# A change to a kernel

A Trainium2 kernel in raw Bass. Each change is traced through the code before it is run; then its result is given, and at the end why.

## The inputs

From the reference program:

~~~python
D_MODEL = 1024
BATCH = 1
SEQ = 512
DEPTH = 1
DEC_BATCH = 8
DEC_SEQ = 4
PAST_LEN = 4096
PAGE_SIZE = 128
MLSTM_WIDTH = D_MODEL // 2
MLSTM_HEADS = 4
MLSTM_DK = MLSTM_WIDTH // MLSTM_HEADS
MLSTM_DV = MLSTM_WIDTH // MLSTM_HEADS
CONV_WIDTH = D_MODEL - MLSTM_WIDTH
CONV_KERNEL = 31
CONV_GROUPS = 8
MIX_WIDTH = MLSTM_WIDTH + CONV_WIDTH
CHUNK = 64
IN_COLS = 4 * MLSTM_WIDTH + 2 * MLSTM_HEADS + 2 * CONV_WIDTH
PEER_HEADS = 8
N_KEYS = 128
N_EXPERTS = N_KEYS * N_KEYS
PEER_TOPK = 16
PEER_KEY_DIM = 256
PEER_HALF = PEER_KEY_DIM // 2
PEER_BLOCK = 256
EPS = 1e-6
kernel_name = 'hymba_mlstm_conformer_peer_step'
_drawn_inputs = setup_inputs
def setup_inputs(seed: int = 0) -> dict:
    key = jax.random.key(seed)
    ks = jax.random.split(key, 24)
    f32 = jnp.float32
    nrm = lambda k, s: jax.random.normal(k, s, dtype=f32)
    x_prompt = nrm(ks[0], (BATCH, SEQ, D_MODEL))
    x_sample = nrm(ks[1], (DEC_BATCH, DEC_SEQ, D_MODEL))
    state_C = 0.1 * nrm(ks[2], (DEPTH, DEC_BATCH, MLSTM_HEADS, MLSTM_DK, MLSTM_DV))
    state_n = 0.5 * nrm(ks[3], (DEPTH, DEC_BATCH, MLSTM_HEADS, MLSTM_DK))
    state_m = nrm(ks[4], (DEPTH, DEC_BATCH, MLSTM_HEADS))
    state_conv = 0.5 * nrm(ks[5], (DEPTH, DEC_BATCH, CONV_KERNEL - 1, CONV_WIDTH))
    norm_mix = 1.0 + 0.02 * nrm(ks[6], (DEPTH, D_MODEL))
    w_in = nrm(ks[7], (DEPTH, D_MODEL, IN_COLS)) * D_MODEL ** -0.5
    b_i = 0.1 * nrm(ks[8], (DEPTH, MLSTM_HEADS))
    b_f = 3.0 + 0.5 * nrm(ks[9], (DEPTH, MLSTM_HEADS))
    b_gates = jnp.concatenate([b_i, b_f], axis=-1)
    w_dw = nrm(ks[10], (DEPTH, CONV_KERNEL, CONV_WIDTH)) * CONV_KERNEL ** -0.5
    b_dw = 0.02 * nrm(ks[11], (DEPTH, CONV_WIDTH))
    gn_gain = 1.0 + 0.02 * nrm(ks[12], (DEPTH, CONV_WIDTH))
    gn_bias = 0.02 * nrm(ks[13], (DEPTH, CONV_WIDTH))
    w_out = nrm(ks[14], (DEPTH, MIX_WIDTH, D_MODEL)) * MIX_WIDTH ** -0.5
    norm_ffn = 1.0 + 0.02 * nrm(ks[15], (DEPTH, D_MODEL))
    w_query = nrm(ks[16], (DEPTH, D_MODEL, PEER_HEADS * PEER_KEY_DIM)) * D_MODEL ** -0.5
    keys1 = nrm(ks[17], (DEPTH, PEER_HEADS, N_KEYS, PEER_HALF)) * PEER_HALF ** -0.5
    keys2 = nrm(ks[18], (DEPTH, PEER_HEADS, N_KEYS, PEER_HALF)) * PEER_HALF ** -0.5
    u_experts = nrm(ks[19], (DEPTH, N_EXPERTS, D_MODEL)) * D_MODEL ** -0.5
    v_experts = 0.1 * nrm(ks[20], (DEPTH, N_EXPERTS, D_MODEL))
    norm_final = 1.0 + 0.02 * nrm(ks[21], (D_MODEL,))
    return {'x_prompt': x_prompt, 'x_sample': x_sample,
            'state_C': state_C, 'state_n': state_n, 'state_m': state_m, 'state_conv': state_conv,
            'norm_mix': norm_mix, 'w_in': w_in, 'b_gates': b_gates, 'w_dw': w_dw, 'b_dw': b_dw,
            'gn_gain': gn_gain, 'gn_bias': gn_bias, 'w_out': w_out, 'norm_ffn': norm_ffn,
            'w_query': w_query, 'keys1': keys1, 'keys2': keys2, 'u_experts': u_experts,
            'v_experts': v_experts, 'norm_final': norm_final}
def setup_inputs(seed=0):
    import zlib
    import numpy as np
    out = dict(_drawn_inputs(seed))
    spreads = {}
    factors = {'b_dw': 3.539, 'gn_gain': 5.921, 'gn_bias': 7.27, 'norm_ffn': 8.0, 'norm_final': 2.741}
    for name, (base, spread) in spreads.items():
        noise = np.random.default_rng([zlib.crc32(name.encode()), seed]).standard_normal(out[name].shape)
        drawn = base * np.exp(spread * noise) if base else spread * noise
        out[name] = __import__('jax').numpy.asarray(drawn.astype(out[name].dtype))
    for name, factor in factors.items():
        out[name] = (out[name] * factor).astype(out[name].dtype)
    return out
~~~

## The kernel

This version passes the check below. Parts that the changes do not touch are left out, as marked.

~~~python
import concourse.bass as bass
from concourse import mybir
from contextlib import ExitStack
D = 1024
KC = D // 128
SEQ, NB, NT = 512, 8, 4
NS = NB * NT
H = 4
CC = 4
TAPS = 31
HIST = TAPS - 1
QC = 16
# ... lines 13 to 24 left out
GROUPS = [(1,), (2, 3, 4, 0)]
COL = [384, 0, 0, 128, 256]
WIDTH = [128, 384 + NS]
PROMPT_W = [128, 384]
MAX_W, MAX_P = 384 + NS, 384
# ... lines 30 to 52 left out
KINDS_IN = [("g", c) if h == 0 else ("a", c) for c in range(CC) for h in range(2)] + \
           [(kind, c) for kind in "kqov" for c in range(H)]
KINDS = [[KINDS_IN[i] for i in FIRST_IN], KINDS_IN]
# ... lines 56 to 62 stand in the diff
TOTAL = sum(N_PICK)
N_PART = TOTAL // PART
LEAD = 44
# ... lines 66 to 72 left out
def plan_gathers():
    plan, u = [], 0
    for n in range(0, TOTAL, 4):
        while u < min(TOTAL, n + LEAD) and not (u in LATE_PICKS and n < u):
            plan.append(("u", u))
# ... lines 78 to 91 left out
        times, before = taken.get(slot, (0, None))
# ... lines 93 to 100 left out
def order_of_banks():
    jobs = []
    def inputs(g):
        jobs.extend(("xT", t, half) for t in GROUPS[g] for half in range(2))
    def project(g, lo, hi):
        jobs.extend(("in", g, i) for i in range(lo, hi))
    def outputs(g):
        if g == 0:
            jobs.extend([("out", 0, 0), ("out", 0, 1), ("x2T", 1, 0), ("x2T", 1, 1)])
        else:
            jobs.extend(("out", g, j) for j in range(N_OUT))
            jobs.extend(("x2T", t, half) for t in GROUPS[g][1:] for half in range(2))
        for head in HEADS[g]:
            jobs.extend((kind, g, c) for kind in ("query", "score") for c in (2 * head, 2 * head + 1))
    inputs(0)
    project(0, 0, 4)
    jobs += [("gates", 0), ("gffn",)]
    project(0, 4, 16)
    jobs += [("mean", "first", 0), ("cols", 1)]
    project(0, 16, 18)
    jobs.append(("kTr", 1))
# ... lines 122 to 130 stand in the diff
    inputs(1)
    jobs.append(("gates", 1))
    project(1, 0, 12)
    jobs.append(("conv", 1, 0))
    project(1, 12, 14)
    jobs.append(("conv", 1, 1))
    project(1, 14, 16)
    jobs.append(("cols", 2))
    project(1, 16, 18)
    jobs += [("conv", 1, 2), ("kTr", 2), ("state", 2)]
    project(1, 18, 20)
    jobs += [("mean", "rest", 0), ("conv", 1, 3), ("mean", "rest", 1)]
    project(1, 20, 21)
    jobs.append(("mean", "rest", 2))
    project(1, 21, 22)
    jobs += [("mean", "rest", 3), ("var", "rest", 0)]
    project(1, 22, 23)
    jobs.append(("var", "rest", 1))
    project(1, 23, 24)
    jobs += [("var", "rest", 2), ("dens", 2), ("var", "rest", 3), ("hT", 2)]
    jobs.extend(("early", j) for j in range(6))
    jobs.append(("mean", "sample", 0))
    jobs.extend(("early", j) for j in range(6, N_OUT))
    jobs += [("var", "sample", 0), ("x2T", 2, 0), ("x2T", 2, 1)]
    early(0)
    jobs.append(("cols", 3))
    early(1)
    jobs += [("kTr", 3), ("state", 3), ("dens", 3)]
    early(2)
    jobs += [("hT", 3), ("cols", 4)]
    early(3)
    jobs += [("kTr", 4), ("state", 4), ("dens", 4), ("hT", 4), ("cols", 0), ("kTr", 0), ("state", 0), ("dens", 0), ("hT", 0)]
    outputs(1)
    return {name: n for n, name in enumerate(jobs)}
# ... lines 165 to 167 left out
NORMS = {"first": (0, slice(0, 128), [(0, slice(0, 2)), (1, slice(2, 4))]),
         "rest": (1, slice(0, MAX_P), [(2, slice(0, 1)), (3, slice(1, 2)), (4, slice(2, 3)), (5, slice(3, 4))]),
# ... lines 170 to 205 left out
    def done(self, but=0):
        if self.n - but > 0:
            self.engine.wait_ge(self.sem, self.n - but)
def build(nc, a, o):
# ... lines 210 to 212 left out
    with ExitStack() as ctx:
# ... lines 214 to 230 left out
        actT = view(actT_flat, 0, k=KC, n=MAX_W)
# ... lines 232 to 234 left out
        region = sb("region", [128, 4 * H * MAX_W])
# ... lines 236 to 269 left out
        scratch = sb("scratch", [128, 2432])
# ... lines 271 to 300 left out
        ident = sb("ident", [128, 128])
# ... lines 302 to 315 left out
        gffn = sb("gain_ffn", [128, KC])
# ... lines 317 to 319 left out
        wdw = sb("w_dw", [128, CC, TAPS])
        bdw = sb("b_dw", [128, CC])
# ... lines 322 to 348 left out
        ld_keys, ld_state, ld_gain, ld_gain_y = sem("ld_keys"), sem("ld_state"), sem("ld_gain"), sem("ld_gain_y")
# ... lines 350 to 353 left out
        pp_full, pp_free = sem("pp_full"), [sem(f"pp_free{i}") for i in range(2)]
# ... lines 355 to 374 left out
        s_act, s_dve, s_pool = sem("s_act"), sem("s_dve"), sem("s_pool")
        N_CONST, C_IDENT = 23, 2
        def filled(eng, job):
            eng.wait_ge(pp_full, J[job] + 1)
        def evacuated(eng, job):
            eng.wait_ge(pp_free[J[job] % 2], J[job] // 2 + 1)
        def bank(job):
            return pp[J[job] % 2]
        def free(job):
            return pp_free[J[job] % 2]
# ... lines 385 to 421 left out
        def _(sp):
# ... lines 423 to 442 left out
            sp.dma_start(keys_flat[:, :], a["keys_T"].rearrange("p c k -> p (c k)")).then_inc(ld_keys, 16)
# ... lines 444 to 493 left out
        def _(pool):
# ... lines 495 to 499 left out
            step(pool.memset(ident[:, :], 0.0))
# ... lines 501 to 503 left out
            const(pool.affine_select(out=ident[:, :], in_=ident[:, :], compare_op=ALU.not_equal, fill=1.0,
# ... lines 505 to 550 left out
            pool.wait_ge(ld_wg, 16)
            for at in range(2):
                pool.tensor_copy(wg[:, :, 32 * at:32 * at + H], wg_in[:, :, H * at:H * at + H]).then_inc(wg_spread, 1)
# ... lines 554 to 559 stand in the diff
                if j == 0:
                    step(pool.tensor_scalar(out, win, wdw[:, POOL_CHUNK, 0:1], bdw[:, POOL_CHUNK:POOL_CHUNK + 1], ALU.mult, ALU.add))
                    continue
                if j > 2:
                    step.done(but=1)
                step(pool.tensor_scalar(products[j % 2], win, wdw[:, POOL_CHUNK, j:j + 1], None, ALU.mult))
                step.done()
                ins = pool.tensor_tensor(out, out, products[j % 2], ALU.add)
                if j < POOL_TAPS - 1:
# ... lines 569 to 574 left out
            for kind, n in PLAN:
# ... lines 576 to 585 left out
                if (kind, n) == ("u", WIDER_AT):
                    filled(pool, ("score", 1, LAST_SCORE))
                    pool.wait_ge(out_c, 16 * H)
                if before is None and s < N_OUT:
                    filled(pool, ("out", 0, s // 4))
                if before is None and s == X_SLOT:
                    pool.wait_ge(v_done, 4)
                if before is None and s == W_SLOT:
                    filled(pool, ("query", 0, QC - 1))
# ... lines 595 to 607 left out
        def _(pe):
            done, points = [0], [-1]
            def job(name):
                n = J[name]
                if n >= 2:
                    pe.wait_ge(pp_free[n % 2], n // 2)
                return pp[n % 2]
# ... lines 615 to 617 left out
            def transposes(name, rows, block_of, count, us):
                p = job(name)
                for i in range(count):
                    ins = pe.transpose(p[:, i * 128:i * 128 + rows], block_of(i), ident[0:rows, 0:rows])
# ... lines 622 to 624 left out
                pe.wait_ge(w_land[w_place(n)], 16 * w_times[n])
                return w_slot[w_place(n)]
            def by_columns(name, n, width, lo=0):
# ... lines 628 to 635 stand in the diff
            def by_rows(name, n, tiles):
                w = weights(n)
                p = job(name)
                for i, t in enumerate(tiles):
                    for k in range(KC):
                        ins = pe.matmul(p[0:ROWS[t], i * 128:(i + 1) * 128], actT[:, k, cols_of(t)], w[:, k, :],
# ... lines 642 to 644 left out
            def inputs(g):
# ... lines 646 to 656 left out
                for t in GROUPS[g]:
                    for half in range(2):
                        evacuated(pe, ("xT", t, half))
                if g:
                    gate_columns(g)
            def gate_columns(g):
# ... lines 663 to 665 left out
                for k in range(KC):
                    ins = pe.matmul(p[0:36, 0:WIDTH[g]], wg[:, k, :], actT[:, k, 0:WIDTH[g]], start=(k == 0), stop=(k == KC - 1))
                ins.then_inc(pp_full, 1)
                keep()
            def project_in(g, lo, hi):
                for i in range(lo, hi):
                    n = g * N_W + i
                    if KINDS[g][i][0] == "v":
                        by_rows(("in", g, i), n, GROUPS[g])
                    else:
                        by_columns(("in", g, i), n, WIDTH[g])
            def by_group(kind, unit, i):
                g, cols, steps = NORMS[unit]
                count, chunks = steps[i]
                src = cv[g] if kind == "mean" else ct[g]
                if kind == "var":
                    pe.wait_ge(squared, count + 1)
                elif g == 0:
                    pe.wait_ge(conv_done, 2 * i + 1)
                elif unit == "sample":
                    pe.wait_ge(conv_s_done, 1)
                else:
                    for c in range(chunks.start, chunks.stop):
                        evacuated(pe, ("conv", g, c))
                p = job((kind, unit, i))
                p = p[:, :].rearrange("p (c n) -> p c n", c=chunks.stop - chunks.start)
                for c in range(chunks.start, chunks.stop):
                    ins = pe.matmul(p[:, c - chunks.start, 0:cols.stop - cols.start], halves[:, :], src[:, c, cols], start=True, stop=True)
                ins.then_inc(pp_full, 1)
                keep()
# ... lines 696 to 706 left out
            def scores_in_chunk(t):
# ... lines 708 to 713 left out
                for kind, k in enumerate((1, 3, 4, 5)):
                    pe.transpose(p[0:rows, 4 * kind:4 * kind + 4], R[:, k, 0:rows], ident[0:4, 0:4])
# ... lines 716 to 720 left out
                for i in range(12, 16):
                    evacuated(pe, ("in", g, i))
# ... lines 723 to 741 left out
            def keys_by_rows(t):
                g = group_of(t)
                p = job(("kTr", t))
                for i in range(8, 12):
                    evacuated(pe, ("in", g, i))
                for h in range(H):
                    ins = pe.transpose(p[0:ROWS[t], h * 128:(h + 1) * 128], kT[g][:, h, cols_of(t)], ident[:, :])
                ins.then_inc(pp_full, 1)
                keep()
            def within_chunk(t):
# ... lines 752 to 754 left out
                for i in range(N_IN):
                    if KINDS[g][i][0] == "v":
                        evacuated(pe, ("in", g, i))
# ... lines 758 to 761 left out
                p = job(("dens", t))
# ... lines 763 to 768 left out
                evacuated(pe, ("kTr", t))
# ... lines 770 to 778 left out
                    keep()
            def heads_back(t):
                rows = ROWS[t]
                pe.wait_ge(hs_ready, MO[t] + 1)
# ... lines 783 to 795 stand in the diff
                                ins = pe.matmul(p[i][:, j * 128:(j + 1) * 128], actT[:, k, 0:128], w[:, k, :],
                                                start=(j == 0 and k == 0), stop=(k == KC - 1), skip_group_check=True)
                        if ks[0]:
                            ins.then_inc(pp_full, 1)
# ... lines 800 to 821 left out
            def turned(g, tiles):
                for j in (N_OUT - 2, N_OUT - 1):
                    if g:
                        evacuated(pe, ("early", j) if tiles == (2,) else ("out", 1, j))
                for t in tiles:
                    if t == 0:
                        pe.wait_ge(diag_ready, DIAG_ORDER.index("residual") + 1)
                    for half in range(2):
                        if g == 0:
                            evacuated(pe, ("out", 0, half))
                        blocks = [slice((4 * half + i) * 128, (4 * half + i + 1) * 128) for i in range(4)]
                        if t:
                            transposes(("x2T", t, half), 128, lambda i: x[:, t, blocks[i]], 4, 1.0)
                            continue
                        p = job(("x2T", 0, half))
                        for i in range(4):
# ... lines 838 to 847 stand in the diff
                for c in (2 * head, 2 * head + 1):
                    at = N_IN + N_OUT + c if g == 0 else Q_1 + (c - 2 * EARLY) % QC
                    by_columns(("query", g, c), at, WIDTH[g], lo)
# ... lines 851 to 858 stand in the diff
                        ins = pe.matmul(p[low:low + rows, COL[t]:COL[t] + 128], qry[g][:, c % 2, cols_of(t)],
                                        keys[:, c, :], start=True, stop=True)
                    ins.then_inc(pp_full, 1)
                    keep()
            def early_head(head):
                for c in (2 * head, 2 * head + 1):
                    by_columns(("query", 2, c), EARLY_Q + c, 128)
                for c in (2 * head, 2 * head + 1):
                    p = job(("score", 2, c))
                    evacuated(pe, ("query", 2, c))
                    pe.matmul(p[:, 0:128], qry_2[:, c % 2, :], keys[:, c, :], start=True, stop=True).then_inc(pp_full, 1)
                    keep()
            def experts(upto):
                for n in range(4 * done[0], 4 * upto, 4):
# ... lines 873 to 876 left out
                    if n == FIRST[t]:
# ... lines 878 to 882 left out
                        for half in range(2):
                            pe.matmul(total[0:rows, half * 512:(half + 1) * 512], (perm if t else ident)[0:rows, 0:rows],
# ... lines 885 to 902 left out
            for i in range(14):
                pe.matmul(A1[:, 0:128], ident[:, :], ident[:, :], start=True, stop=True)
            inputs(0)
            project_in(0, 0, 4)
            gate_columns(0)
            pe.wait_ge(consts, N_CONST)
            p = job(("gffn",))
            pe.wait_ge(ld_gffn, 16)
            pe.transpose(p[:, 0:KC], gffn_rows, ident[0:KC, 0:KC]).then_inc(pp_full, 1)
            project_in(0, 4, 16)
            by_group("mean", "first", 0)
            scores_in_chunk(1)
            project_in(0, 16, 18)
            keys_by_rows(1)
            project_in(0, 18, 20)
# ... lines 918 to 927 stand in the diff
                query_head(0, head)
            inputs(1)
            project_in(1, 0, 12)
            conv(0)
            project_in(1, 12, 14)
            conv(1)
            project_in(1, 14, 16)
            scores_in_chunk(2)
            project_in(1, 16, 18)
# ... lines 937 to 939 left out
            project_in(1, 18, 20)
            by_group("mean", "rest", 0)
            conv(3)
            by_group("mean", "rest", 1)
            project_in(1, 20, 21)
            by_group("mean", "rest", 2)
            project_in(1, 21, 22)
            by_group("mean", "rest", 3)
            by_group("var", "rest", 0)
            project_in(1, 22, 23)
            by_group("var", "rest", 1)
            project_in(1, 23, 24)
            by_group("var", "rest", 2)
            within_chunk(2)
            by_group("var", "rest", 3)
# ... lines 955 to 957 left out
            by_group("mean", "sample", 0)
            for j in range(6, N_OUT):
                output_early(j)
            by_group("var", "sample", 0)
# ... lines 962 to 989 left out
        def _(dve):
# ... lines 991 to 993 left out
            def bc(ap, axis, shape):
                return ap.unsqueeze(axis).broadcast_to(shape)
# ... lines 996 to 1014 left out
            def gates(p):
# ... lines 1016 to 1027 left out
                if t == 0:
                    shape = [128, PART, NS]
                    dve.tensor_tensor(spots, bc(z[:, :], 2, shape), bc(fold[:, :], 1, shape), ALU.mult).then_inc(z_ready, 1)
# ... lines 1031 to 1071 left out
            def conv(chunks, between):
                n = PROMPT_W[0]
                for j in range(TAPS):
                    if j in between:
                        between[j]()
                    for c in chunks:
                        out = cv[0][:, c, 0:n]
                        win = up[:, c, j:j + n]
                        if j == 0:
                            step(dve.tensor_scalar(out, win, wdw[:, c, 0:1], bdw[:, c:c + 1], ALU.mult, ALU.add))
                        else:
                            step.done(but=len(chunks) - 1)
                            step(dve.scalar_tensor_tensor(out=out, in0=win, scalar=wdw[:, c, j:j + 1], in1=out,
                                                          op0=ALU.mult, op1=ALU.add))
# ... lines 1086 to 1092 left out
            def root1(t):
# ... lines 1094 to 1100 left out
                dve.tensor_scalar(diag[0:rows, DIAG[t]:DIAG[t] + rows], ident[0:rows, 0:rows], rstd[0:rows, 0, t:t + 1], None,
                                  ALU.mult).then_inc(diag_ready, 1)
            def gate_rows(g):
                n = WIDTH[g]
                evacuated(dve, ("gates", g))
# ... lines 1106 to 1115 left out
            def gated(g, run):
                n = PROMPT_W[g]
                last = 2 * run.stop - 1
                evacuated(dve, ("in", g, last))
                evacuated(dve, ("in", g, last - 1))
                if g == 1:
                    dve.tensor_tensor(us[:, run, :, HIST:], us[:, run, :, HIST:],
                                      ct[g][:, run, MAX_P:MAX_W].rearrange("p c (b t) -> p c b t", t=NT),
                                      ALU.mult).then_inc(us_ready, 1)
                dve.tensor_tensor(up[:, run, HIST:HIST + n], up[:, run, HIST:HIST + n], ct[g][:, run, 0:n],
# ... lines 1126 to 1132 stand in the diff
                        step(dve.tensor_scalar(rest, win, wdw[:, c, j:j + 1], None, ALU.mult))
                    else:
# ... lines 1135 to 1141 stand in the diff
            def convolutions(between):
                gated(0, RUNS[0])
                dve.wait_ge(ld_conv, 16 * 4)
# ... lines 1145 to 1149 left out
            def taps(c):
                if c == 0:
                    dve.wait_ge(w_spread, 1)
                else:
                    filled(dve, ("conv", 1, c - 1))
                shape = [128, SHIFTS * TAP_GROUPS, 32]
                dve.tensor_tensor(taps_4, bc(fold[:, :], 1, shape), bc(w_4[:, c, :, :].rearrange("p i g -> p (i g)"), 2, shape),
                                  ALU.mult).then_inc(taps_made, 1)
                keep()
            def conv_sample(t):
# ... lines 1160 to 1164 left out
                step(dve.tensor_tensor(taps_s, us[:, :, :, t:t + TAPS], bc(wdw[:, :, :], 2, [128, CC, NB, TAPS]), ALU.mult))
                step.done()
                step(dve.tensor_reduce(out[:, :, :, t], taps_s, AX.X, ALU.add))
                if t == NT - 1:
                    step.done()
                    all_ = cv[1][:, :, MAX_P:MAX_W]
                    dve.tensor_tensor(all_, all_, bc(bdw[:, :], 2, [128, CC, NS]), ALU.add).then_inc(conv_s_done, 1)
                keep()
            def centre(unit, only=None):
                g, cols_, steps = NORMS[unit]
                n = cols_.stop - cols_.start
                for i, (_, chunks) in enumerate(steps):
                    if only not in (None, i):
                        continue
                    job = ("mean", unit, i)
                    filled(dve, job)
                    p = bank(job)[:, :].rearrange("p (c n) -> p c n", c=chunks.stop - chunks.start)
# ... lines 1182 to 1184 left out
                    dve.nop(nofuse=True).then_inc(free(job), 1)
                    keep()
            def scale(unit, only=None):
                g, cols_, steps = NORMS[unit]
                for i, (_, chunks) in enumerate(steps):
                    if only not in (None, i):
                        continue
                    evacuated(dve, ("var", unit, i))
# ... lines 1193 to 1197 left out
            def rows_of(t):
# ... lines 1199 to 1203 left out
                step(dve.tensor_tensor_scan(b, keepS[:, :] if sample else ones[0:4, :].broadcast_to([4, rows]), rowsIF[:, 1, span], 0.0,
                                            ALU.mult, ALU.add))
# ... lines 1206 to 1208 left out
                if sample:
# ... lines 1210 to 1212 left out
                    first = bt(gx)[:, :, 0:1]
                    step(dve.tensor_tensor(first, first, m0[:, :].unsqueeze(2), ALU.max))
                    step.done()
                    step(dve.tensor_tensor_scan(M, dropS[:, :], gx, NEG, ALU.add, ALU.max))
# ... lines 1217 to 1221 left out
                    carried = bc(m0[:, :], 2, [4, NB, NT])
# ... lines 1223 to 1237 left out
            def exponents(t):
# ... lines 1239 to 1245 left out
                dve.nop(nofuse=True).then_inc(free(job), 1)
# ... lines 1247 to 1251 left out
            def keys_weighted(t):
# ... lines 1253 to 1255 left out
                dve.tensor_tensor(kw[0:rows, :, :], bank(job)[0:rows, :].rearrange("p (h e) -> p h e", h=H),
                                  bc(cols[0:rows, 3, :], 2, [rows, H, 128]), ALU.mult).then_inc(free(job), 1)
# ... lines 1258 to 1264 left out
            def carried(t):
# ... lines 1266 to 1268 left out
                dve.tensor_tensor(num[0:rows, :, :], bank(job)[0:rows, :].rearrange("p (h e) -> p h e", h=H),
                                  bc(cols[0:rows, 1, :], 2, [rows, H, 128]), ALU.mult).then_inc(free(job), 1)
                keep()
            def normalise(t):
                rows = ROWS[t]
                full = [rows, H, 128]
                wi = cols[0:rows, 1, :]
                inner = pA[0:rows, :].rearrange("p (h e) -> p h e", h=H)
                ns = nsm[:, :, :].rearrange("p h b -> p (h b)")
                job = ("dens", t)
                p = bank(job)
                filled(dve, job)
                if t == 1:
                    step(dve.tensor_copy(npr[:, :], p[:, DN:DN + H]))
                elif t == 0:
                    step(dve.tensor_tensor(ns, ns, decS[:, :], ALU.mult))
                    step(dve.tensor_tensor(dtmp[0:rows, :, :], p[0:rows, DB:DB + H * NB].rearrange("p (h b) -> p h b", h=H),
                                           bc(bmask[:, :], 1, [rows, H, NB]), ALU.mult))
                    step.done()
                    step(dve.tensor_tensor(ns, ns, p[:, DN:DN + H * NB], ALU.add))
                    step(dve.tensor_reduce(den[0:rows, :], dtmp[0:rows, :, :], AX.X, ALU.add))
                    step.done()
                    step(dve.tensor_tensor(den[0:rows, :], den[0:rows, :], wi, ALU.mult))
                else:
                    step(dve.tensor_tensor(npr[:, :], npr[:, :], dec[:, :], ALU.mult))
                    step(dve.tensor_tensor(den[:, :], p[:, DB:DB + H], wi, ALU.mult))
                    step.done()
                    step(dve.tensor_tensor(npr[:, :], npr[:, :], p[:, DN:DN + H], ALU.add))
                if t == 1:
                    step(dve.tensor_copy(den[:, :], p[:, DA:DA + H]))
                else:
                    step.done()
                    step(dve.tensor_tensor(den[0:rows, :], den[0:rows, :], p[0:rows, DA:DA + H], ALU.add))
                step.done()
                dve.nop(nofuse=True).then_inc(free(job), 1)
                step(dve.scalar_tensor_tensor(out=den[0:rows, :], in0=den[0:rows, :], scalar=-1.0, in1=den[0:rows, :],
                                              op0=ALU.mult, op1=ALU.max))
                dve.wait_ge(att_a, MO[t] + 1)
                if t != 1:
                    evacuated(dve, ("state", t))
                    step(dve.tensor_tensor(num[0:rows, :, :], num[0:rows, :, :], inner, ALU.add))
                step.done()
                step(dve.tensor_tensor(den[0:rows, :], den[0:rows, :], cols[0:rows, 2, :], ALU.max))
                step.done()
                step(dve.reciprocal(den[0:rows, :], den[0:rows, :]))
                step.done()
                dve.tensor_tensor(num[0:rows, :, :], inner if t == 1 else num[0:rows, :, :], bc(den[0:rows, :], 2, full),
                                  ALU.mult).then_inc(hs_ready, 1)
                keep()
            def new_state(t):
# ... lines 1319 to 1337 left out
                dve.nop(nofuse=True).then_inc(free(job), 1)
                dve.nop(nofuse=True).then_inc(att_done, 1)
                keep()
            def sample_state(unit):
# ... lines 1342 to 1345 left out
                dve.tensor_tensor(part, part, (A1 if half else A0)[:, :], ALU.add).then_inc(cs_added, 1)
                keep()
            def residual(g, j):
# ... lines 1349 to 1358 left out
                ins.then_inc(free(job), 1)
                keep()
            def residual_early(j):
# ... lines 1362 to 1364 left out
                dve.tensor_tensor(x[:, 2, span], x[:, 2, span], bank(job)[:, 0:128], ALU.add).then_inc(free(job), 1)
# ... lines 1366 to 1393 left out
            def pairs(table, q, nq):
                for i, ni, j, nj, at in table:
                    dst = cands[:, q, at:at + ni * nj]
                    if ni == 1:
                        step(dve.tensor_tensor(dst, both[:, q, 0, i:i + 1].broadcast_to([128, nq, nj]), both[:, q, 1, j:j + nj], ALU.add))
                    elif nj == 1:
                        step(dve.tensor_tensor(dst, both[:, q, 0, i:i + ni], both[:, q, 1, j:j + 1].broadcast_to([128, nq, ni]), ALU.add))
                    else:
                        shape = [128, nq, ni, nj]
                        step(dve.tensor_tensor(dst.rearrange("p h (i j) -> p h i j", i=ni),
                                               both[:, q, 0, i:i + ni].unsqueeze(3).broadcast_to(shape),
                                               both[:, q, 1, j:j + nj].unsqueeze(2).broadcast_to(shape), ALU.add))
            def tag(hs, n, width):
                shape = [128, n, width]
                step(dve.scalar_tensor_tensor(out=tagged[:, hs, 0:width], in0=bc(iota[:, 0:width], 1, shape), scalar=float(1 << TAG_BITS),
                                              in1=ceid[:, hs, 0:width], op0=ALU.mult, op1=ALU.add))
            def differ(found, h, k, width):
                shape = [128, k.stop - k.start, width]
                step(dve.tensor_tensor(found, bc(tagged[:, h, 0:width], 1, shape), bc(pos.bitcast(u32)[:, h, k], 2, shape), ALU.bitwise_xor))
# ... lines 1413 to 1443 left out
            def experts_of(t, part, heads):
                found = hit
                p = parts_before(t) + part
                if p >= LATE_PARTS:
                    evacuated(dve, ("score", 1, LAST_SCORE))
# ... lines 1449 to 1463 left out
            def first_eight():
                s = [score_of(1, c) for c in range(2)]
                topu = topi.bitcast(u32)
                posu = pos.bitcast(u32)
                q = slice(0, 4, 2)
                step(dve.memset(cands[:, 0, TOPK // 2:TOPK], LOW))
# ... lines 1470 to 1478 stand in the diff
                        dve.tensor_copy(topf[:, 0:2, k], topu[:, 0:2, k]).then_inc(scores_read, 1)
                        dve.wait_ge(scores_read, 1)
                    else:
# ... lines 1482 to 1491 left out
                    step(dve.tensor_tensor(sub[:, 0, k], best[:, 0, k], best[:, 0, 0:1].broadcast_to([128, 8]), ALU.subtract))
                    step.done()
                def experts_at(k, width):
                    found = hit[:, k, 0:width].bitcast(u32)
                    differ(found, 0, k, width)
                    dve.tensor_reduce(idx[:, k], found, AX.X, ALU.min).then_inc(picked, 1)
                near, far = slice(0, 8), slice(8, 16)
                lists_of(near)
                pairs(PAIRS_NEAR, q, 2)
                step.done()
                tag(slice(0, 1), 1, FAR)
                yield
# ... lines 1504 to 1538 left out
            filled(dve, ("xT", 1, 1))
            dve.tensor_tensor(actT[:, 4:8, 0:128], bank(("xT", 1, 1))[:, :].rearrange("p (k n) -> p k n", k=4),
                              bc(gmix[:, 4:8], 2, [128, 4, 128]), ALU.mult).then_inc(free(("xT", 1, 1)), 1)
            dve.wait_ge(consts, N_CONST)
            def heads_of_first():
                keys_weighted(1)
                weighted(1)
            convolutions([{3: lambda: gate_rows(0), 20: lambda: gated(0, RUNS[1]), 26: lambda: rows_after(0)},
# ... lines 1547 to 1560 stand in the diff
            sum_of_squares(1, 1, region[:, 5120:6144])
            dve.wait_ge(sumsq2, 1)
            dve.reciprocal(rstd[:, 1, 1:2], ss[:, 1, 1:2]).then_inc(rstd2, 1)
# ... lines 1564 to 1585 left out
            centre("rest", 0)
            taps(3)
            centre("rest", 1)
            centre("rest", 2)
            centre("rest", 3)
            scale("rest", 0)
            scale("rest", 1)
            normalise(2)
            scale("rest", 2)
            scale("rest", 3)
# ... lines 1596 to 1614 left out
            normalise(3)
# ... lines 1616 to 1622 left out
            normalise(4)
# ... lines 1624 to 1628 left out
            normalise(0)
# ... lines 1630 to 1636 left out
            dve.tensor_scalar(diag[0:NS, DIAG[0]:DIAG[0] + NS], ident[0:NS, 0:NS], rstd[0:NS, 1, 0:1], None, ALU.mult).then_inc(diag_ready, 1)
# ... lines 1638 to 1647 left out
        def _(act):
# ... lines 1649 to 1678 left out
            def spread_T(name, t, half, gains):
                rows = ROWS[t]
                job = (name, t, half)
                filled(act, job)
                for i in range(4):
                    k = 4 * half + i
                    ins = A(actT[:, k, cols_of(t)], bank(job)[:, i * 128:i * 128 + rows], ACT.Copy, scale=gains[:, k:k + 1])
                ins.then_inc(free(job), 1)
                keep()
# ... lines 1688 to 1693 left out
            def gate_rows(g):
# ... lines 1695 to 1700 left out
                A(rowsIF[:, 1, 0:n], bank(job)[32:32 + H, 0:n], ACT.Identity, bias=bf[:, :]).then_inc(free(job), 1)
# ... lines 1702 to 1709 left out
            def input_chunk(g, i):
# ... lines 1711 to 1740 left out
                ins.then_inc(free(job), 1)
# ... lines 1742 to 1778 left out
            def conv_out(c):
# ... lines 1780 to 1782 left out
                A(cv[1][:, c, 0:MAX_P], bank(job)[:, 0:MAX_P], ACT.Identity, bias=bdw[:, c:c + 1]).then_inc(free(job), 1)
# ... lines 1784 to 1793 left out
            def deviations(unit, only=None):
                g, cols_, steps = NORMS[unit]
                n = cols_.stop - cols_.start
                for i, (_, chunks) in enumerate(steps):
# ... lines 1798 to 1802 left out
                    A(ct[g][:, chunks, cols_], p[:, :, 0:n], ACT.Sqrt, bias=eps[:, :]).then_inc(free(job), 1)
# ... lines 1804 to 1847 left out
            def query_head(g, head):
                n = WIDTH[g]
                lo = 128 if g and head < EARLY else 0
                tiles = GROUPS[g][1:] if lo else GROUPS[g]
                for c in (2 * head, 2 * head + 1):
                    job = ("query", g, c)
                    filled(act, job)
                    A(qry[g][:, c % 2, lo:n], bank(job)[:, lo:n], ACT.Copy).then_inc(free(job), 1)
# ... lines 1856 to 1860 left out
                for c in (2 * head, 2 * head + 1):
                    job = ("score", g, c)
                    filled(act, job)
                    for t in tiles:
                        if t == 0:
                            part = slice(c // 4 * NS, (c // 4 + 1) * NS)
                            ins = A(score_of(0, c % 4)[part], bank(job)[part, COL[0]:COL[0] + 128], ACT.Copy)
                        else:
                            ins = A(score_of(t, c), bank(job)[:, cols_of(t)], ACT.Copy, scale=rstd[:, 1, t:t + 1])
                        if t != tiles[-1]:
                            step(ins)
                    ins.then_inc(free(job), 1)
                    keep()
            def early_head(head):
                for c in (2 * head, 2 * head + 1):
                    job = ("query", 2, c)
                    filled(act, job)
                    A(qry_2[:, c % 2, :], bank(job)[:, 0:128], ACT.Copy).then_inc(free(job), 1)
# ... lines 1879 to 1881 left out
                for c in (2 * head, 2 * head + 1):
                    job = ("score", 2, c)
                    filled(act, job)
                    A(score_of(2, c), bank(job)[:, 0:128], ACT.Copy, scale=rstd[:, 1, 2:3]).then_inc(free(job), 1)
# ... lines 1886 to 1904 left out
            def project_in(g, lo, hi):
                for i in range(lo, hi):
                    input_chunk(g, i)
            act.wait_ge(consts, 1)
            step(A(scratch[:, 0:1], eps[:, :], ACT.Sqrt))
# ... lines 1910 to 1913 left out
            A(diag[:, DIAG[1]:DIAG[1] + 128], ident[:, :], ACT.Copy, scale=rstd[:, 0, 1:2]).then_inc(diag_ready, 1)
            act.wait_ge(ld_gmix, 16)
            inputs(0)
            project_in(0, 0, 4)
            gate_rows(0)
            filled(act, ("gffn",))
            A(gffn[:, :], bank(("gffn",))[:, 0:KC], ACT.Copy).then_inc(free(("gffn",)), 1)
            project_in(0, 4, 8)
            log_rows(0)
            project_in(0, 8, 12)
            exp_rows(1)
            project_in(0, 12, 16)
            squares("first", 0)
            project_in(0, 16, 18)
# ... lines 1928 to 1940 stand in the diff
                query_head(0, head)
                if head == 3:
                    norm1_rest(1)
            inputs(1)
            project_in(1, 0, 8)
            log_rows(1)
            project_in(1, 8, 9)
            shifts(0)
            project_in(1, 9, 10)
# ... lines 1950 to 1952 left out
            project_in(1, 10, 12)
            exp_rows(2)
            conv_out(0)
            project_in(1, 12, 14)
            conv_out(1)
            project_in(1, 14, 16)
            project_in(1, 16, 18)
            exp_scores(2)
            conv_out(2)
            project_in(1, 18, 20)
            conv_out(3)
            squares("rest", 0)
            project_in(1, 20, 21)
            squares("rest", 1)
            squares("rest", 2)
            project_in(1, 21, 22)
            squares("rest", 3)
            deviations("rest", 0)
            project_in(1, 22, 23)
            deviations("rest", 1)
            project_in(1, 23, 24)
            deviations("rest", 2)
            deviations("rest", 3)
            for i in range(4):
                silus("rest", i)
            exp_rows(3)
            squares("sample")
            for j in (N_OUT - 2, N_OUT - 1):
                evacuated(act, ("early", j))
            deviations("sample")
            act.wait_ge(conv_s_done, 1)
            square2(2, scratch[:, 0:D])
            sums_sqrt(2, 3, 128)
            for half in range(2):
                spread_T("x2T", 2, half, gffn)
# ... lines 1988 to 2010 left out
            for j in (N_OUT - 2, N_OUT - 1):
                evacuated(act, ("out", 1, j))
            act.wait_ge(cs_new, 2 * H)
            for i, t in enumerate((0, 3, 4)):
                square2(t, region[:, 3328 + i * D:3328 + (i + 1) * D])
# ... lines 2016 to 2018 left out
            for t in (3, 4, 0):
                for half in range(2):
                    spread_T("x2T", t, half, gffn)
# ... lines 2022 to 2080 left out
~~~

## The check

Each version is built for the chip and then run in the instruction-level simulator with its race detector on. The run must end, and the outputs must be finite and agree with the reference within bounds. A version can fail by a data race, a semaphore race, a deadlock, NaN or inf, wrong values, a read of memory that it has not written, or a refusal by the build. The simulator fills memory that was never written with NaN and refuses most reads of bytes that still belong to an earlier tile.

## Change 1, to the kernel above

~~~diff
--- before.py
+++ after.py
@@ -56,7 +56,7 @@
 RUNS = [slice(0, 2), slice(2, 4)]
 CONV_RUNS = [(0, 1), (2,)]
 POOL_CHUNK = 3
-POOL_TAPS = 24
+POOL_TAPS = 27
 PART = 32
 N_PICK = [PICKS * NS // 128] + [PICKS] * 4
 FIRST = [sum(N_PICK[s] for s in ORDER[:EO[t]]) for t in range(5)]
@@ -122,9 +122,9 @@
     project(0, 18, 20)
     jobs.append(("var", "first", 0))
     project(0, 20, 22)
-    jobs.append(("dens", 1))
+    jobs += [("dens", 1), ("mean", "first", 1)]
     project(0, 22, 24)
-    jobs += [("mean", "first", 1), ("hT", 1), ("var", "first", 1)]
+    jobs += [("var", "first", 1), ("hT", 1)]
     outputs(0)
     def early(head):
         jobs.extend((kind, 2, c) for kind in ("query", "score") for c in (2 * head, 2 * head + 1))
@@ -554,6 +554,8 @@
             out = cv[0][:, POOL_CHUNK, :]
             products = [region[:, 2048 + 128 * i:2176 + 128 * i] for i in range(2)]
             pool.wait_ge(ld_conv, 16 * 4)
+            step(pool.tensor_scalar(products[0], ident[:, :], wdw[:, POOL_CHUNK, 0:1], bdw[:, POOL_CHUNK:POOL_CHUNK + 1], ALU.mult, ALU.add))
+            step.done()
             pool.wait_ge(u_ready, 2)
             for j in range(POOL_TAPS):
                 win = up[:, POOL_CHUNK, j:j + PROMPT_W[0]]
@@ -628,8 +630,6 @@
                 w = weights(n)
                 p = job(name)
                 for k in range(KC):
-                    if name == ("query", 0, 0) and k % 4 == 0:
-                        evacuated(pe, ("x2T", 1, k // 4))
                     ins = pe.matmul(p[:, lo:width], w[:, k, :], actT[:, k, lo:width], start=(k == 0), stop=(k == KC - 1))
                 ins.then_inc(pp_full, 1)
                 keep()
@@ -783,13 +783,11 @@
                 transposes(("hT", t), rows, lambda h: num[0:rows, h, :], H, 1.0)
             def output_first():
                 pe.wait_ge(att_done, 1)
-                p = {}
+                p = [job(("out", 0, i)) for i in range(2)]
                 for ks in (range(0, 4), range(4, 8)):
                     if ks[0]:
                         pe.wait_ge(mix_c, CC)
                     for i in range(2):
-                        if ks[0] == 0:
-                            p[i] = job(("out", 0, i))
                         for j in range(4):
                             w = weights(N_IN + 4 * i + j)
                             for k in ks:
@@ -838,10 +836,11 @@
                             ins = pe.matmul(p[:, i * 128:i * 128 + NS], x[0:NS, 0, blocks[i]], diag[0:NS, DIAG[0]:DIAG[0] + NS], start=True, stop=True)
                         ins.then_inc(pp_full, 1)
                         keep()
-                if g:
-                    for t in tiles:
-                        for half in range(2):
-                            evacuated(pe, ("x2T", t, half))
+                for t in tiles:
+                    for half in range(2):
+                        evacuated(pe, ("x2T", t, half))
+                if g == 0:
+                    pe.wait_ge(ld_keys, 16)
             def query_head(g, head):
                 lo = 128 if g and head < EARLY else 0
                 tiles = GROUPS[g][1:] if lo else GROUPS[g]
@@ -851,8 +850,6 @@
                 for c in (2 * head, 2 * head + 1):
                     p = job(("score", g, c))
                     evacuated(pe, ("query", g, c))
-                    if (g, c) == (0, 0):
-                        pe.wait_ge(ld_keys, 16)
                     for t in tiles:
                         rows = ROWS[t]
                         low = c // 4 * NS if t == 0 else 0
@@ -918,10 +915,10 @@
             by_group("var", "first", 0)
             project_in(0, 20, 22)
             within_chunk(1)
+            by_group("mean", "first", 1)
             project_in(0, 22, 24)
-            by_group("mean", "first", 1)
+            by_group("var", "first", 1)
             heads_back(1)
-            by_group("var", "first", 1)
             output_first()
             turned(0, (1,))
             for head in range(PH):
@@ -1126,7 +1123,7 @@
                                   ALU.mult).then_inc(u_ready, 1)
                 keep()
             def rest_of_pool_chunk():
-                n, c, rest = PROMPT_W[0], POOL_CHUNK, region[:, 2304:2304 + PROMPT_W[0]]
+                n, c, rest = PROMPT_W[0], POOL_CHUNK, scratch[:, 512:512 + PROMPT_W[0]]
                 for j in range(POOL_TAPS, TAPS):
                     win = up[:, c, j:j + n]
                     if j == POOL_TAPS:
@@ -1135,7 +1132,6 @@
                         step.done()
                         step(dve.scalar_tensor_tensor(out=rest, in0=win, scalar=wdw[:, c, j:j + 1], in1=rest,
                                                       op0=ALU.mult, op1=ALU.add))
-                normalise(1)
                 step.done()
                 dve.wait_ge(conv_pool, 1)
                 dve.tensor_tensor(cv[0][:, c, 0:n], cv[0][:, c, 0:n], rest, ALU.add).then_inc(conv_done, 1)
@@ -1470,9 +1466,9 @@
                 step(dve.memset(cands[:, 2, TOPK // 2:TOPK], 0.0))
                 def lists_of(k):
                     for c in range(2):
-                        evacuated(dve, ("score", 0, c))
                         step(dve.max(topv[:, c, k], s[c]))
-                        step.done()
+                    step.done()
+                    for c in range(2):
                         step(dve.max_index(topu[:, c, k], topv[:, c, k], s[c]))
                     step.done()
                     if k.start:
@@ -1547,14 +1543,12 @@
                           {4: lambda: centre("first", 0), 12: lambda: exponents(1), 20: heads_of_first,
                            28: lambda: scale("first", 0)}])
             evacuated(dve, ("gffn",))
+            normalise(1)
             centre("first", 1)
             new_state(1)
             scale("first", 1)
             residual(0, 0)
             residual(0, 1)
-            filled(dve, ("x2T", 1, 1))
-            dve.tensor_tensor(actT[:, 4:8, 0:128], bank(("x2T", 1, 1))[:, :].rearrange("p (k n) -> p k n", k=4),
-                              bc(gffn[:, 4:8], 2, [128, 4, 128]), ALU.mult).then_inc(free(("x2T", 1, 1)), 1)
             dve.wait_ge(x_sums, 1)
             for j in range(2):
                 evacuated(dve, ("out", 0, j))
@@ -1928,13 +1922,15 @@
             exp_scores(1)
             project_in(0, 18, 20)
             deviations("first", 0)
-            project_in(0, 20, 24)
+            project_in(0, 20, 22)
             squares("first", 1)
+            project_in(0, 22, 24)
             deviations("first", 1)
             silus("first", 0)
             silus("first", 1)
             spread_w()
-            spread_T("x2T", 1, 0, gffn)
+            for half in range(2):
+                spread_T("x2T", 1, half, gffn)
             act.wait_ge(x_sums, 2)
             sums_sqrt(1, 2, 128)
             for head in range(PH):
~~~

### Trace

1. Hunks in order.
 - `POOL_TAPS` goes from 24 to 27.
 - The job list becomes dens 1, mean first 1, in 22, in 23, var first 1, hT 1.
 - Pool gains a `tensor_scalar` into `products[0]` (region 2048:2176) that reads `ident`, `wdw` and `bdw`, placed before `u_ready`.
 - `by_columns` loses its x2T waits.
 - `output_first` takes both banks up front.
 - `turned` waits for x2T in group 0 as well, and takes over the `ld_keys` wait.
 - `query_head` loses its `ld_keys` wait.
 - The PE calls are reordered to match the job list.
 - `rest` moves from region 2304:2432 to scratch 512:640, and `normalise(1)` leaves that function.
 - `lists_of` loses `evacuated(dve, ("score", 0, c))` and is split into two loops.
 - DVE calls `normalise(1)` after the convolutions and drops its x2T evacuation.
 - ACT splits `project_in(0, 20, 24)` around `squares("first", 1)` and spreads both x2T halves.

2. Taps. Pool runs j = 0..26. DVE starts at j = 27, where `if j == POOL_TAPS` makes the plain product, then adds j = 28, 29 and 30. Together that is 31 taps, each once. `conv_pool` is still awaited before the sum.

3. Does the job list match PE order? PE runs `within_chunk(1)`, mean first 1, `project_in(0, 22, 24)`, var first 1, `heads_back(1)`. The list reads dens, mean, in 22, in 23, var, hT. They agree, so each `pp_full` target is met by its own job.

4. Is there a cycle over the two banks? Let dens be job d.
 - Mean is d+1. It needs `conv_done` 3, reached by DVE before `normalise(1)`, and the bank of d-1 (in 21), which ACT frees in `project_in(0, 20, 22)`.
 - in 22 is d+2 and needs dens freed. `normalise(1)` does that, waiting only for dens and `att_a`, both from the earlier `within_chunk(1)`; at t = 1 it skips the state wait.
 - in 23 is d+3 and needs mean freed, which `centre("first", 1)` does.
 - var is d+4. It waits `squared` 2, which ACT produces in `squares("first", 1)` before it turns to in 22, and in 22 freed.
 - hT is d+5 and needs in 23 freed by ACT. `hs_ready` came from `normalise(1)`.
 - `new_state(1)` follows `centre` on DVE, and `scale("first", 1)` follows it, needing var evacuated by ACT's `deviations`.
 Every arrow points to earlier work, so no cycle shows.

5. `output_first` takes d+6 and d+7 together. They need var freed by `deviations("first", 1)` and job d+5 (hT) freed. The printed end of `new_state` frees its job and then raises `att_done`, for which PE waits first. The named job is in left-out lines, but both takes precede `mix_c` only by waits on earlier jobs. The list `p` indexes 0 and 1 as the dictionary did.

6. x2T. Could query 0 read `actT` before it is spread? The two x2T halves are now both evacuated by ACT `spread_T`, one increment each from `ins.then_inc(free(job), 1)`. `turned(0, (1,))` waits for both before `query_head(0, 0)`, which closes the removed `k % 4` wait. ACT uses `gffn`, which ACT itself wrote much earlier and which already scaled half 0 in the passing code's ACT stream. ACT overwrites `actT` only after `filled`, hence after PE's output matmuls, which precede the transposes in PE's in-order matmul stream.

7. `ld_keys`: `if g == 0: pe.wait_ge(ld_keys, 16)` runs in `turned(0, (1,))`, ahead of every score matmul on PE. Later heads and `early_head` come after it on the same queue, so that move holds.

8. Pool's new instruction. Its operands are all SBUF, legal for GpSimd, and [128, 128] fits `products[0]`. `step.done()` follows it. `wdw` and `bdw` are covered by `ld_conv` 64. `ident` comes from Pool's own `affine_select`; whether Pool awaits its completion is in lines 505 to 550, left out. Earlier users of region 2048:2176 are also not printed. Later, product j = 2 overwrites `products[0]`, which no add read: the first add, at j = 1, reads `products[1]`.

9. `rest` in scratch 512:640 is 128 columns, inside 2432. The printed users of scratch are ACT's column 0 and the much later `square2(2, scratch[:, 0:D])`, which follows `deviations("sample")`. Other views are left out. No printed line conflicts.

10. `lists_of`. Who orders DVE's read of the scores after ACT's write? `s = [score_of(1, c) for c in range(2)]`. The writer is ACT's `query_head(0, 0)`: `A(score_of(t, c), bank(job)[:, cols_of(t)], ACT.Copy, scale=rstd[:, 1, t:t + 1])`, whose last instruction does `then_inc(free(job), 1)`. The removed `evacuated(dve, ("score", 0, c))` waited exactly on that increment. By the new code, c = 0 issues `dve.max(topv[:, 0, k], s[0])` and c = 1 issues `dve.max(topv[:, 1, k], s[1])`, with only DVE's own `step.done()` after them. The `memset`s before them touch `cands` only. `step.done()` waits on DVE's own count and says nothing of ACT.

11. Can an earlier DVE wait stand in? Before the left-out stretch, DVE waits for `x_sums` 1, for out 0 0 and out 0 1, and for `sumsq2` 1, then computes `rstd` column 1 and raises `rstd2`. All of these precede the score jobs: in the job list, out 0 0 and out 0 1 come before x2T, then query 0 and 1, then score 0 and 1. ACT's score copy even takes as its scale the `rstd` that DVE has just been producing. So these waits prove nothing about the scores. The Trainium skill's overview states that engines run in parallel and meet only through semaphores, so ACT's write and DVE's read are unordered by them.

12. The call of `first_eight` lies in left-out lines. A later wait there, such as `gated(1, ...)` waiting on both bank parities, would cover the scores if it preceded the first step. The passing code's per-c wait inside the loop fits a call early enough to overlap with ACT's score work, but no printed line fixes its position.

13. The split loops themselves: `topv` for c = 0 and c = 1 are written, then `step.done()`, then both `max_index` calls read them. The same-engine read after write is covered, and the second `step.done()` covers the readers of `topu`.

14. Weighing. The bank order, x2T, keys, taps and output banks show no fault on printed lines. Step 10 removes the only printed wait between ACT's score write and DVE's `dve.max`, and nothing printed replaces it. The detector is expected to report ACT's write of `score_of(1, 0)` against DVE's read before values matter. The remaining doubt is a covering wait in the left-out caller.

Verdict before the run: it fails with a data race (chance of passing: 32 in 100).

### Result

The version failed with a data race.

~~~text
RaceCondition: Single-core race (core 0)
WRITE(region) without proper synchronization with prior op WRITE(region) which is DVE instruction #159, but this WRITE is only synchronized with DVE instructions through #137.
Prior Instruction I-9146 : DVE MatchReplace out=[dt.float32@region_set+1664:[[6656, 128], [1, 128]]] in=[dt.float32@lists_set:[[492, 128], [1, 8]], dt.float32@region_set+1664:[[6656, 128], [1, 128]]] imm_value=-3e+38  update:S[s_dve]++1
Current Instruction I-12151 : ACT Activation wait:S[pp_full]>=43 out=[dt.float32@region_set+1664:[[6656, 128], [1, 128]]] in=[dt.float32@pp_set:[[1024, 128], [1, 128]], 0, dt.float32@rstd_set+6:[[15, 128], [1, 1]], 0] func=ActivationFunctionType.Copy  update:S[pp_free0]++1
~~~

## Trying a fix

Step 10 found it. `pp_full` 43 is job 42, `("score", 0, 0)`. ACT's copy through `rstd` writes region 1664, where DVE's #159 MatchReplace, further along the same list work, had already written. Each chunk's `evacuated` wait must precede its `dve.max`; the split loops can stay.

~~~diff
--- before.py
+++ after.py
@@ -1467,4 +1467,5 @@
                 def lists_of(k):
                     for c in range(2):
+                        evacuated(dve, ("score", 0, c))
                         step(dve.max(topv[:, c, k], s[c]))
                     step.done()
~~~

Each `dve.max` now follows ACT's increment for its score job, so the in-place MatchReplace follows the copy too. The passing kernel had the same waits at this place, so a deadlock is unlikely. The failed run had reached job 42, past the early bank order, Pool's new instruction and `rest`. What remains is a later user of scratch 512:640 in left-out lines, or another fault hidden behind this one. Chance of passing: 85 in 100.

The patched version passed the check.

The run confirms that the restored wait closes the race and that the rest of the change, the split loops included, passes with it; no hunk was tested alone, and the patched version was not run on a chip. The patch cures the fault and gives up only the dropped wait. On any later call of `lists_of` the wait is already met; only the call with `near` is printed. That the MatchReplace belongs to "the same list work" is inferred from its operands, because its line is left out; the passing run agrees with it.

## Why change 1 failed

The rule is the message's: a write must be synchronized with the prior write. It applies to DVE's in-place rewrite as much as to DVE's read, and `step.done()` counts only DVE's own steps. Before the change, the per-c `evacuated` wait ordered both after ACT's copy.

On a chip, by the Trainium skill's architecture overview, engines run in parallel and meet only through semaphores. DVE could pick experts from stale scores, which is real harm (chip not run).

The trace in hindsight. Step 10 decided it, and it holds. Step 14 is false in one detail: it expected "ACT's write of `score_of(1, 0)` against DVE's read". The message pairs ACT's write with DVE's write, an in-place one which no printed line shows. Steps 5, 8, 9 and 12 rested partly on left-out lines. The result closes step 12's doubt: no wait in the unseen caller covered the scores. The patched version, which differs from the failing one only by the restored wait, settles the doubts of steps 5, 8 and 9 for the simulator only.

To carry over. When a change hoists or drops a cross-engine wait inside a helper, name the increment it waited for and find another wait on that engine that covers it before the first read or in-place write; waiting on the engine's own counter does not order another engine's write.
